# A change to a kernel

A Trainium2 kernel in raw Bass. Each change is traced through the code before it is run; then its result is given, and at the end why.

## The inputs

From the reference program:

~~~python
D_MODEL = 1024
BATCH = 1
SEQ = 1024
DEPTH = 1
GRID_W = 64
CTX_LEN = 256
EPS = 1e-6
HG_HEADS = 4
HG_DIM = 128
HG_WIDTH = HG_HEADS * HG_DIM
CHUNK = 32
ATT_HEADS = 8
ATT_KV_HEADS = 2
HEAD_DIM = 64
ATT_WIDTH = ATT_HEADS * HEAD_DIM
KV_WIDTH = ATT_KV_HEADS * HEAD_DIM
WINDOW = 128
BLOCK = 128
ROPE_THETA = 10000.0
D_FF = ((8 * D_MODEL + 3 * 256 - 1) // (3 * 256)) * 256
CTX_COLS = 3 * HG_WIDTH + 2 * KV_WIDTH
IN_COLS = CTX_COLS + 2 * HG_WIDTH + ATT_WIDTH + 2 * D_MODEL
_first_inputs = first_inputs
_narrow_inputs = first_inputs
N_GROUPS = 4
GROUP_W = D_MODEL // N_GROUPS
MIX_W = N_GROUPS * GROUP_W
SSD_HEAD_DIM = 64
SSD_HEADS = GROUP_W // SSD_HEAD_DIM
SSD_BC_GROUPS = 2
SSD_STATE = 128
SSD_CONV = 3
SSD_CHUNK = 128
SSD_XBC = GROUP_W + 2 * SSD_BC_GROUPS * SSD_STATE
SSD_IN = GROUP_W + SSD_XBC + 2 * SSD_HEADS
NA_HEAD_DIM = 64
NA_HEADS = GROUP_W // NA_HEAD_DIM
NA_KH = 8
NA_KW = 16
NA_QB = 16
NA_KSPAN = 32
NA_IN = 3 * GROUP_W
ML_HEAD_DIM = 64
def setup_inputs(seed=0):
    out = dict(first_inputs(seed))
    for name, value in second_inputs(seed + 1).items():
        if name != "x":
            out[name + "_2"] = value
    return out
def setup_inputs(seed=0):
    import zlib
    import numpy as np
    out = dict(_drawn_inputs(seed))
    spreads = {}
    factors = {'ctx': 3.575,
     'hgrn_lb_logits': 3.073,
     'q_norm_w': 8.0,
     'k_norm_w': 8.0,
     'attn_sinks': 5.25}
    for name, (base, spread) in spreads.items():
        noise = np.random.default_rng([zlib.crc32(name.encode()), seed]).standard_normal(out[name].shape)
        drawn = base * np.exp(spread * noise) if base else spread * noise
        out[name] = jnp.asarray(drawn.astype(out[name].dtype))
    for name, factor in factors.items():
        out[name] = (out[name] * factor).astype(out[name].dtype)
    return out
~~~

## The kernel

This version passes the check below. Parts that the changes do not touch are left out, as marked.

~~~python
import math
from contextlib import ExitStack
import numpy as np
import concourse.bass as bass
from concourse import mybir
F32 = mybir.dt.float32
F32R = mybir.dt.float32r
I32 = mybir.dt.int32
ALU = mybir.AluOpType
ACT = mybir.ActivationFunctionType
AX = mybir.AxisListType
P = 128
# ... lines 13 to 17 left out
HALF = 512
# ... lines 19 to 24 left out
for _name, _w in (
# ... lines 26 to 28 left out
    ("ib", 1), ("fb", 1), ("ml_g", 256), ("hcw", 18), ("hcb", 6), ("hb1", 1), ("hb2", 1), ("hfreq", 2),
# ... lines 30 to 102 left out
        self.big, self.at, self.end = big, at, end
# ... lines 104 to 132 left out
class Program:
# ... lines 134 to 148 left out
        self.ps = ctx.enter_context(nc.psum_tensor("banks", [P, 8, HALF], F32))
# ... lines 150 to 170 left out
        self.vch = self.sem("vector_step")
# ... lines 172 to 199 left out
        at = {n: M_F + 4096 + 2048 * i for i, n in enumerate((
            "b11_low", "b21_low", "b11_high", "b21_high", "b11", "b21", "b12", "t2", "b22", "t3", "b22_high", "b12_high", "b12_low", "b22_low"))}
        raw = {n: self.plain(f"block_{n}", at[n], 4 * HALF)(4, HALF) for n in ("b11", "b21", "b12", "b22", "t2", "t3")}
        raw["t1"], raw["t4"] = raw["b11"], raw["b21"]
        parts = {n: self.rounded(f"block_{n}", at[n], 4 * HALF)(4, HALF) for n in (
            "b11_low", "b21_low", "b11_high", "b21_high", "b22_high", "b12_high", "b12_low", "b22_low")}
# ... lines 206 to 228 left out
    def rounded(self, name, at, n=KT * T):
# ... lines 230 to 237 left out
    def col(self, name, i=0, n=1, parts=P):
        at = PP[name][0] + i
        return self.pp[0:parts, at:at + n]
    def param(self, name, parts=P):
        at, w = PP[name]
# ... lines 243 to 250 left out
        for engine in ("tensor", "scalar", "vector"):
# ... lines 252 to 280 left out
        for engine in ("sync", "tensor", "gpsimd", "vector", "scalar"):
# ... lines 282 to 320 left out
def linear_fm(pg, name, w, ktiles, act, n_tiles, spans, evac, engine, per_group=2, first=None):
# ... lines 322 to 376 left out
    pg.stage(name=name, sync=sync, tensor=tensor, **{engine: read})
# ... lines 378 to 403 left out
    pg.stage(name=name, sync=sync, tensor=tensor, **{engine: read})
# ... lines 405 to 438 left out
        self.pg, self.squares, self.rs = pg, squares, rs
# ... lines 440 to 447 left out
        self.pg.achain(e)(e.activation(v, bank, ACT.Ln, bias=self.pg.eps[:, 0:1], scale=1.0 / D))
        e.activation(v, v, ACT.Exp, scale=-0.5).then_inc(self.rt.sem, 1)
class SplitNorm:
    def __init__(self, pg, scale, shift, high, low, y, rs=None, kept=None):
        self.pg, self.scale, self.shift, self.high, self.low, self.y, self.kept = pg, scale, shift, high, low, y, kept
# ... lines 453 to 482 left out
def linear_split(pg, name, w, evac, act=None, first=None, early=None):
# ... lines 484 to 501 left out
    pg.squares = squares = Squares(pg, [(2 * (i // fills) + t, s) for i, (t, s) in enumerate(place)])
# ... lines 503 to 576 left out
            weights(1)
            early.take(e, 6, early.banks[0])
            early.take(e, 7, early.banks[1])
        if act is not None:
            tiles(4, KT)
        if early is None:
            weights(1)
        for g in range(NG):
            if g + 2 < NG:
                weights(g + 2)
            for q in range(fills):
                i = fills * g + q
                if i == NG * fills - 2:
                    squares.roots.root(e, 0, sum_bank)
                if i == NG * fills - 1:
                    squares.ahead.first_rounded(e, 0, 6)
                e.wait_ge(pg.ps_free, f0 + i + 1)
                squares.square(e, i)
                if i in (NG * fills - 4, NG * fills - 3):
                    squares.ahead.first_weights_high(e, i - (NG * fills - 4))
        squares.ahead.first_rounded(e, 6, KT)
    def vector(e):
        def weights(g):
            if early is not None and not late(g):
                act_split.wait(e, KT)
            for n, c in enumerate(parts(g)):
                high.wait(e, g + 2 if g else n + 1)
                e.tensor_tensor(low_of(g)[:, g % 2, c], pg.slots[(g0 + g) % 2][:, c], SH[:, g % 2, c].bitcast(F32),
                                ALU.subtract).then_inc(split.sem, 1)
        def tiles(a, b):
            for i, k in enumerate(order[a:b], a):
                act_high.wait(e, i + 1)
                e.tensor_tensor(HL[:, k, :], act[:, k, :], HH[:, k, :].bitcast(F32), ALU.subtract).then_inc(act_split.sem, 1)
        if act is not None:
            tiles(0, 4)
        if early is not None:
            act_split.wait(e, 4)
        weights(0)
        if early is not None:
            weights(1)
        elif act is not None:
            tiles(4, KT)
        if early is None:
            weights(1)
        if first:
            first(e)
        if early is not None:
            early.add(e)
            tiles(4, KT)
        e.wait_ge(pg.ps_free, f0)
        for g in range(NG):
            for q in range(fills):
                t, s = place[fills * g + q]
                f = f0 + fills * g + q
                e.wait_ge(pg.ps_full, f + 1)
                evac(e, 2 * g + t, s, pg.ps[:, f % 8, :], (s * HALF, (s + 1) * HALF)).then_inc(pg.ps_free, 1)
                i = fills * g + q
                squares.add(e, i)
                if i in (NG * fills - 4, NG * fills - 3):
                    squares.ahead.first_weights_low(e, i - (NG * fills - 4))
                if i == NG * fills - 2:
                    squares.ahead.first_scaled(e, 0, 6)
            if g + 2 < NG:
                weights(g + 2)
        squares.ahead.first_scaled(e, 6, KT)
    squares.raw_free = lambda e: split.wait(e, NG + 1)
    pg.stage(name=name, sync=sync, tensor=tensor, scalar=scalar, vector=vector)
def filter_network(pg, xs):
    pg.rn_all = pg.perm_left(2 * 256)
    rn = pg.rn_all.rearrange("p (o x) -> p o x", o=2)
    pg.filter_sum, pg.filter_diff = (pg.scratch_dram(f"filter_{n}", P, NCH, 512) for n in ("sum", "diff"))
    win = Mem(pg.big, M_B1 + 6144, M_W1)(NCH, 256)
    m = Mem(pg.big, M_W1 + KT * TC, M_ROOTS)
    feats, e1, e2, e3 = (m(T) for _ in range(4))
    w1, w2, w3 = m(64), m(64), m(1024)
    HT, scr = m(2, 1024), m(2, 1024)
    SUM, DIFF = (v.rearrange("p (a b) -> p a b", a=2) for v in (e2, e3))
    tables, windows = pg.sem("filter_tables_loaded"), pg.sem("filter_window_loaded")
    a_rd, r_rd, s_rd, f_rd, f_cp = (pg.sem(f"hy_{n}") for n in ("layer", "angle", "sine", "filter", "filter_windowed"))
    sq_rd, ss_rd, rt_rd = (pg.shared_sem(f"norm_{n}", c) for n, c in (("squares", NCH), ("sums", NCH), ("roots", 1)))
    d_rd, stored = pg.sem("hy_sum_and_difference"), [pg.sem(f"hy_filter_stored_{n}") for n in range(2)]
    r64 = slice(0, 64)
    wide = lambda v: v.rearrange("p (o x) -> p o x", o=2)
    filter_bank = lambda c: 2 + 2 * ((c + 1) % 2)
    def sync_load(e):
        for dst, src in ((feats[0:HY_F], "hy_feats"), (w1[0:HY_F], "hy_w1"), (w2[0:64], "hy_w2"), (w3[0:64], "hy_w3")):
            e.dma_start(dst, pg.d[src]).then_inc(tables, 16)
        e.dma_start(win, pg.d["hy_window"]).then_inc(windows, 16)
    def sync_store(e):
        for c in range(NCH):
            e.wait_ge(d_rd, c + 1)
            e.dma_start(pg.filter_sum[:, c, :], SUM[:, c % 2, :]).then_inc(stored[c % 2], 16)
            e.dma_start(pg.filter_diff[:, c, :], DIFF[:, c % 2, :]).then_inc(stored[c % 2], 16)
# ... lines 670 to 683 stand in the diff
            if c < NCH:
                if c >= 2:
                    e.wait_ge(f_cp, c - 1)
                for s in range(2):
                    mm = e.matmul(pg.ps[:, filter_bank(c) + s, :], e1[r64, c * P:(c + 1) * P], w3[r64, s * HALF:(s + 1) * HALF],
                                  start=True, stop=True)
                mm.then_inc(f_rd, 1)
            if c:
                sq_rd.wait(e, c)
                for o in range(2):
                    for d in range(2):
                        mm = e.matmul(pg.ps[:, 6 + o, 0:256], pg.ones, scr[:, (c - 1) % 2, 512 * o + 256 * d:512 * o + 256 * d + 256],
                                      start=(c == 1 and d == 0), stop=(c == NCH and d == 1))
                mm.then_inc(ss_rd.sem, 1)
            if c % 2:
# ... lines 699 to 706 stand in the diff
            if c >= 2:
                ss_rd.wait(e, c - 1)
            e.activation(scr[:, c % 2, :], HT[:, c % 2, :], ACT.Square).then_inc(sq_rd.sem, 1)
            yield 3
        xs.roots(e)
        ss_rd.wait(e, NCH)
        e.activation(rn, pg.ps[:, 6:8, 0:256], ACT.Sqrt, bias=pg.eps[:, 0:1]).then_inc(rt_rd.sem, 1)
# ... lines 714 to 728 stand in the diff
                e.wait_ge(f_rd, c + 1)
                if c >= 2:
                    e.wait_ge(d_rd, c - 1)
                for s in range(2):
                    ins = e.tensor_tensor(HT[:, c % 2, s * HALF:(s + 1) * HALF].rearrange("p (d x) -> p d x", d=2),
                                          pg.ps[:, filter_bank(c) + s, :].rearrange("p (d x) -> p d x", d=2),
                                          win[:, c:c + 1, :].to_broadcast([P, 2, 256]), ALU.mult)
                ins.then_inc(f_cp, 1)
            if c:
                n = c - 1
                sq_rd.wait(e, n + 1)
                if n >= 2:
                    e.wait_ge(stored[n % 2], 32 * (n // 2))
                v = HT[:, n % 2, :].rearrange("p (o d x) -> p o d x", o=2, d=2)
                if n == 0:
                    ch(e.memset(v[0:1, :, 1, :], 0.0))
                ch(e.tensor_tensor(wide(SUM[:, n % 2, :]), v[:, :, 0, :], v[:, :, 1, :], ALU.add))
                e.tensor_tensor(wide(DIFF[:, n % 2, :]), v[:, :, 0, :], v[:, :, 1, :], ALU.subtract).then_inc(d_rd, 1)
            if c % 2:
                yield 1
    def vector_after(e):
        rt_rd.wait(e, 1)
        pg.vchain(e)(e.reciprocal(rn, rn))
    pg.filter_after = vector_after
    def vector_stored(e):
        for n in range(2):
            e.wait_ge(stored[n], 16 * NCH)
    return {"stored": vector_stored, "sync_load": sync_load, "sync_store": sync_store, "tensor": tensor, "scalar": scalar, "vector": vector}
class InputSquares:
    def __init__(self, pg):
        self.pg = pg
        x, ctx = pg.x, pg.ctx_raw
        self.tiles = [(s, k, x[:, k, s * HALF:(s + 1) * HALF]) for s in range(2) for k in range(KT)] + [(2, k, ctx[:, k, :]) for k in range(KT)]
        m = Mem(pg.big, M_ROOTS, M_END - 4 * D)
        rs, buf = m(TA), m(HALF)
        self.rs = [rs[:, 0:HALF], rs[:, HALF:T], rs[:, T:TA]]
        self.sums = [pg.spare[:, 0, 0:HALF], pg.spare[:, 0, HALF:T], pg.spare[:, 1, 0:TC]]
        self.buf = [buf, pg.spare[:, 1, TC:TC + HALF]]
        self.squared, self.added = pg.sem("input_squares"), pg.shared_sem("norm_added", 3 * (KT - 1)).sem
        self.summed, self.logs = pg.sem("input_sums"), pg.shared_sem("norm_logs", 3).sem
    def adds_below(self, i):
        return i - -(-i // KT)
    def scalar(self, e):
        e.wait_ge(self.pg.x_loaded, 32)
        for i, (s, k, v) in enumerate(self.tiles):
            a = self.adds_below(i)
            if k and a >= 2:
                e.wait_ge(self.added, a - 1)
            dst = self.buf[a % 2][:, 0:v.shape[-1]] if k else self.sums[s]
            e.activation(dst, v, ACT.Square).then_inc(self.squared, 1)
            yield
    def pool(self, e):
        for i, (s, k, v) in enumerate(self.tiles):
            a = self.adds_below(i)
            if k:
                e.wait_ge(self.squared, i + 1)
                if a:
                    e.wait_ge(self.added, a)
                e.tensor_tensor(self.sums[s], self.sums[s], self.buf[a % 2][:, 0:v.shape[-1]], ALU.add).then_inc(self.added, 1)
    def tensor(self, e):
        e.wait_ge(self.added, 3 * (KT - 1))
        e.wait_ge(self.squared, 3 * KT)
        for s in range(2):
            e.matmul(self.pg.ps[:, 4 + s, :], self.pg.ones, self.sums[s], start=True, stop=True).then_inc(self.summed, 1)
        e.wait_ge(self.logs, 1)
        e.matmul(self.pg.ps[:, 4, 0:TC], self.pg.ones, self.sums[2], start=True, stop=True).then_inc(self.summed, 1)
    def roots(self, e):
        for s in range(3):
            e.wait_ge(self.summed, s + 1)
            w = self.rs[s].shape[-1]
            e.activation(self.rs[s], self.pg.ps[:, 4 + s % 2, 0:w], ACT.Ln, bias=self.pg.eps[:, 0:1], scale=1.0 / D).then_inc(self.logs, 1)
        e.wait_ge(self.logs, 3)
        for s in range(3):
            e.activation(self.rs[s], self.rs[s], ACT.Exp, scale=-0.5)
def modulation_first(pg):
    ng = MOD_FIRST // 2
    f0 = pg.fill
    pg.fill += ng
    m = Mem(pg.big, M_H, M_W1)
    slots, rows = m(ng, 2 * KT * P), m(2 * ng, D)
# ... lines 809 to 837 left out
    pg.input_squares = xs = InputSquares(pg)
# ... lines 839 to 863 left out
    pg.stage(name="modulation_1", sync=in_turn(filt["sync_load"], sync, filt["sync_store"]), tensor=weave(filt["tensor"], tensor),
             gpsimd=xs.pool, scalar=in_turn(lb_exps, weave(filt["scalar"], scalar)),
             vector=in_turn(lb_terms, weave(filt["vector"], vector), lb_bounds, filt["stored"]))
# ... lines 867 to 870 left out
        self.pg, self.gain = pg, gain
# ... lines 872 to 874 left out
        self.bank = pg.ps[:, 6, :]
# ... lines 876 to 882 left out
        pg, squares = self.pg, self.pg.squares
# ... lines 884 to 890 left out
        pg, squares = self.pg, self.pg.squares
# ... lines 892 to 898 left out
        pg = self.pg
# ... lines 900 to 903 left out
        pg.stage(name=name, sync=sync)
        return 16 * len(self.PIECES)
def setup(pg):
    pg.cond_ready = pg.sem("cond_ready")
    const = pg.sem("constants_set")
    pg.x_loaded = pg.sem("x_loaded")
    pg.ctx_raw = Mem(pg.big, M_W1, M_END)(KT, TC)
# ... lines 911 to 916 left out
        ch = pg.vchain(e)
# ... lines 918 to 926 left out
    pg.stage(name="setup", gpsimd=pool, vector=vector, scalar=scalar, tensor=tensor)
    modulation_first(pg)
def bounds(pg):
    pg.lb = pg.perm_left(8)
    pg.one_minus_lb = pg.perm_left(8)
# ... lines 932 to 940 left out
        ch = pg.vchain(e)
# ... lines 942 to 953 left out
        ch = pg.vchain(e)
# ... lines 955 to 962 left out
def modulation_rest(pg, part, at=None):
# ... lines 964 to 997 left out
def window_attention(pg):
# ... lines 999 to 1006 left out
    S = mx_(4, 641)
# ... lines 1008 to 1012 left out
    pg.hgrn_v, pg.v_kept = pg.scratch_dram("hgrn_values", 4, P, TA // P, P), pg.sem("hgrn_values_stored")
    yat = Mem(pg.big, M_YAT, M_YHG)(4, T)
    pg.yat = yat
# ... lines 1016 to 1057 left out
    pg.stage(name="attention_q", sync=q_sync, tensor=q_tensor)
# ... lines 1059 to 1141 left out
    def p_vector(e):
        ch = pg.vchain(e)
        modulations = mod_steps(e)
        ch(e.tensor_scalar(stat[:, 0, 0:1], pg.col("q_norm"), 0.125, None, ALU.mult))
# ... lines 1146 to 1151 left out
        def scale(t):
# ... lines 1153 to 1155 left out
            e.scalar_tensor_tensor(out=v, in0=v, scalar=stat[:, 0, 0:1] if t < 4 else pg.col("k_norm"),
# ... lines 1157 to 1169 left out
    pg.stage(name="attention_rotate", sync=v_sync, gpsimd=in_turn(pool, mod_pool), scalar=p_scalar,
             tensor=weave(p_tensor, v_tensor), vector=p_vector)
# ... lines 1172 to 1233 left out
    def vector(e):
        ch = pg.vchain(e)
        for p in range(N // 2):
            for i in (2 * p, 2 * p + 1):
# ... lines 1238 to 1246 left out
                e.tensor_scalar(nm[:, i:i + 1], mx[:, i:i + 1], pg.col("sink", h), -1.0, ALU.max,
# ... lines 1248 to 1252 left out
    pg.core_at = core_at = pg.at()
    def gpsimd(e):
# ... lines 1255 to 1257 left out
        for i in range(N):
# ... lines 1259 to 1262 left out
            e.tensor_copy(S[:, i % 4, 640:641], pg.col("sink", h)).then_inc(sinks, 1)
# ... lines 1264 to 1288 left out
    pg.stage(name="attention", tensor=tensor, vector=vector, gpsimd=gpsimd, scalar=scalar)
# ... lines 1290 to 1292 left out
        self.pg, self.f0 = pg, f0
# ... lines 1294 to 1324 left out
        at = self.slot(i)
# ... lines 1326 to 1331 left out
        self.pg, self.ring = pg, ring
# ... lines 1333 to 1338 left out
        pg, (i, s) = self.pg, divmod(p, 2)
# ... lines 1340 to 1343 left out
        bank = pg.ps[:, self.bank(p), :]
        e.matmul(bank, w_hi, pg.h1_high[k][:, a:b], start=(k == 0), stop=False)
        e.matmul(bank, w_hi, pg.h1_low[:, k, a:b], start=False, stop=False)
        mm = e.matmul(bank, w_lo, pg.h1_high[k][:, a:b], start=False, stop=(k == KT - 1))
# ... lines 1348 to 1359 left out
def hgrn(pg):
# ... lines 1361 to 1377 left out
    S = m(16, P)
# ... lines 1379 to 1389 left out
    pg.merge_ring = ring = MergeRing(pg, f0)
    pg.merge_gates = mg = MergeGates(pg, ring)
    (f_rd, l_rd, c_rd, n_rd, e_rd, q_rd, t_rd, k_cp, u_rd, s_rd, sc_rd, sm_rd, o_rd, o_cp,
# ... lines 1393 to 1399 left out
    pg.branches_dram = pg.scratch_dram("branch_inputs", KT, P, T)
    pg.branches_kept = pg.sem("branch_inputs_stored")
    pg.heads_kept = [pg.shared_sem("head_outputs_stored_0", 32), Signal(pg.loaded, 32)]
    pg.hgrn_done = done
# ... lines 1404 to 1447 left out
    def tensor(e):
# ... lines 1449 to 1503 left out
        def chunks(h):
            e.wait_ge(v_loaded[h % 2], 16 * (h // 2 + 1))
            e.wait_ge(q_rd, 2 * h + 2)
            for s in range(STEPS):
# ... lines 1508 to 1514 left out
                if 1 <= s <= 2 * NT:
# ... lines 1516 to 1520 left out
                    if E:
                        e.wait_ge(s_rd, E)
# ... lines 1523 to 1537 left out
                if s >= 2:
# ... lines 1539 to 1541 left out
                    if k >= 2:
                        L = 16 * h + u - 4
                        e.wait_ge(sm_rd, L + 1)
                        e.wait_ge(s_rd, 20 * h + u + 1)
# ... lines 1546 to 1664 left out
    def vector(e):
        ch = pg.vchain(e)
# ... lines 1667 to 1678 left out
        def gated(h):
            y_turned.wait(e, h + 1)
            for s in range(2):
                half = slice(s * HALF, (s + 1) * HALF)
                g = G[:, h % 2, half]
                ins = e.scalar_tensor_tensor(out=g, in0=pg.ps[:, s, :], scalar=pg.col("hg_norm"), in1=g,
# ... lines 1685 to 1700 left out
        for h in range(HEADS):
# ... lines 1702 to 1727 left out
            for s in range(2 * NT + 1):
                if s < 2 * NT:
# ... lines 1730 to 1735 left out
                    if E:
                        e.wait_ge(s_rd, E)
                    for n in range(4):
# ... lines 1739 to 1746 left out
                        else:
                            ins.then_inc(s_rd, 1)
# ... lines 1749 to 1773 left out
    pg.stage(name="hgrn", gpsimd=pool, sync=sync, tensor=tensor, scalar=scalar, vector=vector)
# ... lines 1775 to 1790 left out
    pg.merge_ring_0_used = lambda e: ring.used(e, ring.ALL - 3)
    pg.merge_full = lambda e: ring.used(e, ring.ALL - 1)
# ... lines 1793 to 1907 left out
    pg.stage(name="merge", gpsimd=pool, tensor=tensor, scalar=scalar, vector=vector)
# ... lines 1909 to 1932 left out
        self.pg, self.w, self.scale, self.shift, self.hidden, self.x_kept = pg, w_gu, scale, shift, hidden, x_kept
# ... lines 1934 to 2042 left out
        at = 4 * (n - DIRECT)
# ... lines 2044 to 2052 left out
        pg = self.pg
# ... lines 2054 to 2073 left out
        pg = self.pg
# ... lines 2075 to 2083 left out
        pg = self.pg
# ... lines 2085 to 2118 left out
        bank = self.bank(n, i)
# ... lines 2120 to 2182 left out
        pg = self.pg
# ... lines 2184 to 2211 left out
        at = 4 * (n // 2)
# ... lines 2213 to 2222 left out
        pg = self.pg
# ... lines 2224 to 2236 left out
        pg = self.pg
# ... lines 2238 to 2248 left out
        pg = self.pg
# ... lines 2250 to 2260 left out
        pg = self.pg
# ... lines 2262 to 2314 left out
        pg = self.pg
# ... lines 2316 to 2380 left out
def ffn(pg, name, w_gu, w_down, gate, scale, shift, mod=None, spill=None):
# ... lines 2382 to 2385 left out
    pg.squares = squares = Squares(pg, [(i % KT, i // KT) for i in range(2 * KT)])
# ... lines 2387 to 2533 left out
    pg.stage(name=name, sync=sync, gpsimd=pool, tensor=tensor, scalar=scalar, vector=vector)
# ... lines 2535 to 2541 left out
    pg.squares = squares = Squares(pg, [(t, 0) for t in range(KT)] + [(t, 1) for t in (*top_tiles, *low_tiles)])
# ... lines 2543 to 2801 left out
    pg.stage(name=name, sync=sync, gpsimd=pool, tensor=tensor, scalar=scalar, vector=vector)
    pg.together(name, 2)
def block_1(pg):
    pg.x_kept, pg.kept = pg.scratch_dram("x_kept", P, KT, T), [pg.sem(f"x_kept_{s}") for s in range(2)]
# ... lines 2806 to 2813 left out
NCH = T // C2
TWO_SPANS = [(0, HALF), (HALF, T)]
HY_F = 33
TURN_HI = 6.28125
TURN_LO = 2.0 * math.pi - TURN_HI
ROUND = 1.5 * 2.0 ** 23
# ... lines 2820 to 2853 left out
        ch(e.scalar_tensor_tensor(out=v, in0=v, scalar=0.0, in1=a3, op0=ALU.max, op1=ALU.add))
# ... lines 2855 to 2868 left out
def convolve(pg, e, ch, u, out, w, b, tile):
    n = 6
    ch(e.tensor_scalar(out, u[:, 1:T + 1], pg.col(w, n + tile), pg.col(b, tile), ALU.mult, ALU.add))
    ch(e.scalar_tensor_tensor(out=out, in0=u[:, 0:T], scalar=pg.col(w, tile), in1=out, op0=ALU.mult, op1=ALU.add))
    return e.scalar_tensor_tensor(out=out, in0=u[:, 2:T + 2], scalar=pg.col(w, 2 * n + tile), in1=out,
# ... lines 2874 to 2911 left out
class Projections:
# ... lines 2913 to 3061 left out
    def scalar(self, e, a, b):
# ... lines 3063 to 3065 left out
        for p in range(a, b):
# ... lines 3067 to 3077 left out
            if name == "rows":
                e.activation(m.DTr[:, half], bank[0:64], ACT.Identity, bias=pg.col("dt_bias", parts=64))
# ... lines 3080 to 3092 left out
            if p == 3:
                self.sp.scalar_exp(e)
                e.activation(m.small[0:64, 0:1], pg.col("a_log", parts=64), ACT.Exp).then_inc(self.decay, 1)
# ... lines 3096 to 3188 left out
def ssd(pg, m):
# ... lines 3190 to 3246 left out
    w_rd, u_rd, s_rd = (pg.shared_sem(f"chunk_{n}", len(order)) for n in ("weighted", "updates", "states"))
    def tensor(e):
        for n, (s, d, c) in enumerate(order):
            w_rd.wait(e, n + 1)
            if n >= 2:
                s_rd.wait(e, n - 1)
# ... lines 3253 to 3257 left out
    def vector(e):
# ... lines 3259 to 3261 left out
        for n in range(len(order) + 2):
# ... lines 3263 to 3267 left out
            if n >= 2:
# ... lines 3269 to 3274 left out
                e.tensor_tensor(ST[:, d, nx, :], ST[:, d, nx, :], pg.ps[:, n % 2, 0:256], ALU.add).then_inc(s_rd.sem, 1)
                s_rd.wait(e, n - 1)
# ... lines 3277 to 3373 left out
def neighbourhood(pg, proj):
# ... lines 3375 to 3508 left out
    def vector(e):
# ... lines 3510 to 3512 left out
        for t in range(2):
            ch(e.scalar_tensor_tensor(out=y[:, 2 + t, :], in0=y[:, 2 + t, :], scalar=pg.col("na_g", t), in1=rr,
                                      op0=ALU.mult, op1=ALU.mult))
    return [attention, {"name": "na_norm", "tensor": tensor, "vector": vector, "scalar": scalar}], pool
def mlstm(pg, proj):
# ... lines 3518 to 3576 left out
    def vector(e):
# ... lines 3578 to 3581 left out
        ch(e.tensor_scalar(NB, NB, pg.col("fb", parts=64), -1.0, ALU.add, ALU.mult))
        ch(e.tensor_scalar(LI, LI, pg.col("ib", parts=64), None, ALU.add))
# ... lines 3584 to 3674 left out
    w_rd, u_rd, s_rd = (pg.shared_sem(f"chunk_{n}", len(order)) for n in ("weighted", "updates", "states"))
    def tensor(e):
        for n, (s, d, c) in enumerate(order):
            w_rd.wait(e, n + 1)
            if n >= 2:
                s_rd.wait(e, n - 1)
# ... lines 3681 to 3685 left out
    def vector(e):
# ... lines 3687 to 3689 left out
        for n in range(len(order) + 2):
# ... lines 3691 to 3695 left out
            if n >= 2:
# ... lines 3697 to 3704 left out
                ins.then_inc(s_rd.sem, 1)
                s_rd.wait(e, n - 1)
# ... lines 3707 to 3823 left out
class Hyena:
# ... lines 3825 to 3924 left out
    def conv_vector(self, e):
# ... lines 3926 to 3930 left out
        for t in range(6):
            out = self.XC[:, t, :]
            e.wait_ge(self.middle_tap, t + 1)
            ch(e.scalar_tensor_tensor(out=out, in0=U[:, t, 0:T], scalar=pg.col("hcw", t), in1=out, op0=ALU.mult, op1=ALU.add))
            e.scalar_tensor_tensor(out=out, in0=U[:, t, 2:T + 2], scalar=pg.col("hcw", 12 + t), in1=out, op0=ALU.mult,
# ... lines 3936 to 3954 left out
    def conv_scalar(self, e):
        pg = self.pg
        e.wait_ge(self.u_loaded, 16)
        for t in range(6):
            e.activation(self.XC[:, t, :], self.U[:, t, 1:T + 1], ACT.Identity, bias=pg.col("hcb", t),
                         scale=pg.col("hcw", 6 + t)).then_inc(self.middle_tap, 1)
# ... lines 3961 to 4155 left out
def block_2(pg):
# ... lines 4157 to 4251 left out
    pg.last_norm = LastNorm(pg, lambda k: pg.col("final_g", k))
    pg.stored = pg.sem("output_stored")
    pg.stored_all = pg.last_norm.stage("norm_final", pg.stored)
def block_2_layout(l0, o, gu):
# ... lines 4256 to 4287 left out
    bands = (HY_F - 1) // 2
    tt = np.linspace(0.0, 1.0, T, dtype=f)
    ff = np.linspace(1e-4, bands - 1, bands, dtype=f)
    ang = (f(2.0 * math.pi) * (np.arange(T, dtype=f) / f(T))[:, None] * ff[None]).astype(f)
# ... lines 4292 to 4294 left out
    deltas = np.abs(np.linspace(math.log(1e-2) / 1.5, math.log(1e-2) / 0.3, 256, dtype=f))
    o["hy_window"] = np.exp(-tt[:, None] * deltas[None]).astype(f)[order].reshape(NCH, P, 256).transpose(1, 0, 2)
    turns = (order[:, None] * n[None, 0:T // 2]) % (2 * T) * (np.pi / T)
# ... lines 4298 to 4383 left out
def lay_out(i):
# ... lines 4385 to 4443 left out
    put("hb1", column(np.concatenate([l0["hy_b1_2"], pad])))
    put("hb2", column(np.concatenate([l0["hy_b2_2"], pad])))
    put("hfreq", column(np.stack([np.concatenate([l0["hy_freq_2"][n], pad]) for n in range(2)])))
# ... lines 4447 to 4462 left out
~~~

## The check

Each version is built for the chip and then run in the instruction-level simulator with its race detector on. The run must end, and the outputs must be finite and agree with the reference within bounds. A version can fail by a data race, a semaphore race, a deadlock, NaN or inf, wrong values, a read of memory that it has not written, or a refusal by the build. The simulator fills memory that was never written with NaN and refuses most reads of bytes that still belong to an earlier tile.

## Change 1, to the kernel above

~~~diff
--- before.py
+++ after.py
@@ -670,14 +670,14 @@
     def tensor(e):
         e.wait_ge(tables, 64)
         for layer in range(2):
-            if layer:
-                e.wait_ge(s_rd, 1)
             for s in range(2):
-                mm = e.matmul(pg.ps[0:64, 4 + s, :], w1[0:HY_F] if layer == 0 else w2[r64],
-                              (feats[0:HY_F] if layer == 0 else e1[r64])[:, s * HALF:(s + 1) * HALF], start=True, stop=True)
-            mm.then_inc(a_rd, 1)
-        e.wait_ge(s_rd, 2)
+                if layer:
+                    e.wait_ge(s_rd, s + 1)
+                e.matmul(pg.ps[0:64, 4 + s, :], w1[0:HY_F] if layer == 0 else w2[r64],
+                         (feats[0:HY_F] if layer == 0 else e1[r64])[:, s * HALF:(s + 1) * HALF], start=True, stop=True).then_inc(a_rd, 1)
         for c in range(NCH + 1):
+            if c in (0, NCH // 2):
+                e.wait_ge(s_rd, 3 + c // (NCH // 2))
             if c == NCH:
                 e.wait_ge(f_cp, NCH)
                 xs.tensor(e)
@@ -699,8 +699,10 @@
                 yield 1
     def scalar(e):
         for layer in range(2):
-            e.wait_ge(r_rd, layer + 1)
-            e.activation(e1[r64], e2[r64], ACT.Sin).then_inc(s_rd, 1)
+            for s in range(2):
+                at = slice(s * HALF, (s + 1) * HALF)
+                e.wait_ge(r_rd, 2 * layer + s + 1)
+                e.activation(e1[r64][:, at], e2[r64][:, at], ACT.Sin).then_inc(s_rd, 1)
         yield 1
         for c in range(NCH):
             e.wait_ge(f_cp, c + 1)
@@ -714,15 +716,17 @@
     def vector(e):
         ch = pg.vchain(e)
         for layer in range(2):
-            e.wait_ge(a_rd, layer + 1)
-            x, k = e2[r64], e3[r64]
-            ch(e.tensor_scalar(x, pg.ps[r64, 4:6, :].rearrange("p a b -> p (a b)"), pg.col("hb1" if layer == 0 else "hb2", parts=64),
-                               pg.col("hfreq", layer, parts=64), ALU.add, ALU.mult))
-            ch(e.tensor_scalar(k, x, 1.0 / (2.0 * math.pi), ROUND, ALU.mult, ALU.add))
-            ch(e.tensor_scalar(k, k, -ROUND, None, ALU.add))
-            ch(e.scalar_tensor_tensor(out=x, in0=k, scalar=-TURN_HI, in1=x, op0=ALU.mult, op1=ALU.add))
-            ch(e.scalar_tensor_tensor(out=x, in0=k, scalar=-TURN_LO, in1=x, op0=ALU.mult, op1=ALU.add))
-            e.tensor_scalar(x, x, 3.1415925, -3.1415925, ALU.min, ALU.max).then_inc(r_rd, 1)
+            for s in range(2):
+                at = slice(s * HALF, (s + 1) * HALF)
+                e.wait_ge(a_rd, 2 * layer + s + 1)
+                x, k = e2[r64][:, at], e3[r64][:, at]
+                ch(e.tensor_scalar(x, pg.ps[r64, 4 + s, :], pg.col("hb1" if layer == 0 else "hb2", parts=64),
+                                   pg.col("hfreq", layer, parts=64), ALU.add, ALU.mult))
+                ch(e.tensor_scalar(k, x, 1.0 / (2.0 * math.pi), ROUND, ALU.mult, ALU.add))
+                ch(e.tensor_scalar(k, k, -ROUND, None, ALU.add))
+                ch(e.scalar_tensor_tensor(out=x, in0=k, scalar=-TURN_HI, in1=x, op0=ALU.mult, op1=ALU.add))
+                ch(e.scalar_tensor_tensor(out=x, in0=k, scalar=-TURN_LO, in1=x, op0=ALU.mult, op1=ALU.add))
+                e.tensor_scalar(x, x, 3.1415925, -3.1415925, ALU.min, ALU.max).then_inc(r_rd, 1)
         e.wait_ge(windows, 16)
         for c in range(NCH + 1):
             if c < NCH:
~~~

### Trace

1. The diff, hunk by hunk.
 - Tensor: the two layer matmuls per layer now each increment `a_rd`. Layer 1 waits `s_rd >= s + 1` per half. The `s_rd >= 2` wait before the chunk loop becomes a wait of 3 at c = 0 and `3 + c // (NCH // 2)` at c = NCH // 2. Banks 4 and 5 and e1 are touched.
 - Scalar: one Sin per layer becomes one per 512-column half, waiting `r_rd >= 2 * layer + s + 1` and incrementing `s_rd`. e1 and e2 are touched.
 - Vector: the range-reduction chain runs per half, waiting `a_rd >= 2 * layer + s + 1` and reading one bank, `pg.ps[r64, 4 + s, :]`. e2 and e3 halves are touched.

2. Sizes. e1 is `m(T)`, T = 1024, and the chunk loop reads `e1[r64, c * P:(c + 1) * P]` with P = 128. With chunks covering T, NCH is 8, so `c in (0, NCH // 2)` is c = 0 and c = 4, with waits 3 and 4. Chunks 0 to 3 read columns 0 to 511 and chunks 4 to 7 read 512 to 1023. On e1 alone the waits match the halves. The C2 definition is left out, but the slices by P and HALF agree with this.

3. Semaphore totals. `a_rd` goes to 4 by four matmuls; vector waits 1, 2, 3, 4. `r_rd` goes to 4; scalar waits 1, 2, 3, 4. `s_rd` goes to 4; tensor waits 1, 2, then 3, 4. Each semaphore has one incrementing engine, in program order, and every wait is reachable: matmuls 1 and 2 need only the tables, halves 1 and 2 follow, then 3 and 4. No cycle forms among these three.

4. Does layer 1's matmul overwrite a bank still being read? Matmul 3 (layer 1, s = 0) writes bank 4 after `s_rd >= 1`. That Sin followed `r_rd` 1, which vector issued after the `ch` steps that read bank 4. Matmul 4 writes bank 5 after `s_rd >= 2`, which likewise follows the vector read of bank 5 for layer 0. Both are ordered.

5. Are e1 and e2 safe between layers? Sin 3 writes e1 half 0, which matmul 3 reads; Sin 3 waits `r_rd >= 3`, behind vector's `a_rd >= 3`, behind completion of matmul 3. Sin 4 has the same cover through `a_rd` 4. Vector rewrites e2 half 0 in layer 1 only after `a_rd` 3, hence after Sin 1 has read it. Half 1 goes through `a_rd` 4 and Sin 2. Those hand-overs hold.

6. Operand shapes. `pg.ps[r64, 4 + s, :]` is [64, 512], as is `e2[r64][:, at]`; the old rearrange of two banks is no longer needed. One PSUM input to VectorE, and scalars of one value per partition: legal. Each matmul still writes one bank of 512 fp32.

7. Next, the banks of the chunk loop: `filter_bank = lambda c: 2 + 2 * ((c + 1) % 2)`. At c = 0 this is 2 + 2 * 1 = 4; at c = 1 it is 2; at c = 2 it is 4 again. The loop `for s in range(2)` writes `pg.ps[:, filter_bank(c) + s, :]`, so chunk 0 writes banks 4 and 5, the same banks as the layer results.

8. Which wait stands before chunk 0's write of bank 5? Only `s_rd >= 3`; the `f_cp` wait needs `c >= 2`, and `if c:` skips the sums wait. There is no yield between the layer loop and chunk 0 either. `s_rd` 3 is layer 1, half 0. It follows `r_rd` 3, the last op of vector's layer 1, s = 0 block.

9. When does vector read bank 5 for layer 1? In its next block: `e.wait_ge(a_rd, 4)`, then `ch(e.tensor_scalar(x, pg.ps[r64, 4 + s, :], ...` with s = 1. That instruction comes after the one that increments `r_rd` to 3, so reaching `r_rd` 3 and `s_rd` 3 says nothing about it. The wait that would cover it is `s_rd >= 4`, which tensor does not meet until c = 4. In the old code `s_rd >= 2` stood before chunk 0 and covered the single read of both banks.

10. Does another path order the pair? PE program order puts chunk 0 after matmul 4, but that orders writer with writer, not vector's read. Vector's `f_rd` wait comes after its own layer blocks and guards vector against tensor, not the reverse. None of the printed lines orders the two.

11. The overlap is also likely in time. After `r_rd` 3, scalar runs Sin 3 over 512 columns while vector starts its bank 5 read; the moment `s_rd` reaches 3, PE writes bank 4 and then bank 5. Matmul 4 needs only Sin 2, so it may or may not be long done. The Trainium skill states that a TensorE write and a VectorE read of one bank and quadrant at once raise `PSUM_COLLISION`, and that hardware does not arbitrate. If the matmul wins outright, filter products replace the layer 1 sums on partitions 0 to 63.

12. Bank 4 at chunk 0: its last layer read is vector's s = 0 block, before `r_rd` 3, so `s_rd >= 3` does cover it. Only bank 5 is exposed.

13. The remaining reuse: SUM and DIFF view e2 and e3, with slot c % 2 over one 512-column half. `SUM[:, 0]` is first written at vector's c = 1, after f_rd and `sq_rd`. The Square increments behind `sq_rd` come after Sin 4 on ScalarE, a strict FIFO queue, so e2 has been read by then. e3 is read and written by vector alone before that, in chained steps. These stand.

14. Weighing: counts, e1, e2, e3 and bank 4 are covered. Bank 5 at chunk 0 is not: a TensorE write and a VectorE read on the same 64 partitions have no ordering on any schedule, so the race detector should report it before any wrong value is compared. Expected failure: a data race on PSUM bank 5.

Verdict before the run: it fails with a data race (chance of passing: 4 in 100).

### Result

The version failed with a data race.

~~~text
PsumBankConflict: PSUM bank conflict (core 0): PE WRITE(banks) and the earlier DVE READ(banks) both use PSUM bank 5, partitions 0-31, and nothing orders them: the earlier instruction is DVE instruction #28 and engine PE is only synchronized with DVE instructions through #27.
Prior Instruction I-22010 : DVE TensorScalarPtr wait:S[hy_layer]>=4 out=[dt.float32@work_set+23040:[[36224, 64], [1, 512]]] in=[dt.float32@banks_set+2560:[[4096, 64], [1, 512]], dt.float32@parameters_set+742:[[2560, 64], [1, 1]], dt.float32@parameters_set+744:[[2560, 64], [1, 1]]] op0=AluOpType.add reverse0=False op1=AluOpType.mult reverse1=False apply_transpose=False is_tensor_scalar_addr=False is_scalar_tensor_tensor=False is_tensor_tensor_scan=False negate_second_output=False  update:S[vector_step]++1
Current Instruction I-2572 :  PE Matmult out=[dt.float32@banks_set+2560:[[4096, 128], [1, 512]]] in=[dt.float32@work_set+25216:[[36224, 64], [1, 512]], dt.float32@work_set+21504:[[36224, 64], [1, 128]]] start_tensor_calc=True stop_tensor_calc=True tile_size=(64, 128) tile_position=(0, 0)  update:S[hy_filter]++1
~~~

## Trying a fix

Steps 8 and 9 found this. I-2572 is chunk 0's `s = 1` matmul into bank 5. DVE #28, I-22010, waiting `hy_layer` 4, is layer 1's second bank read. PE needs an order behind it; `r_rd` 4 supplies that without waiting for the last Sin.

~~~diff
--- before.py
+++ after.py
@@ -686,4 +686,6 @@
                     e.wait_ge(f_cp, c - 1)
                 for s in range(2):
+                    if c == 0 and s:
+                        e.wait_ge(r_rd, 4)
                     mm = e.matmul(pg.ps[:, filter_bank(c) + s, :], e1[r64, c * P:(c + 1) * P], w3[r64, s * HALF:(s + 1) * HALF],
                                   start=True, stop=True)
~~~

The fourth `r_rd` increment follows vector's chained read of bank 5, so chunk 0's second matmul is ordered behind it. It needs only layer matmuls already issued, so no cycle forms. All four increments are counted, and `s_rd` 4 still guards the upper half of e1 at chunk 4. The remaining risk is a fault in the left-out weave or chain helpers that the first message hid; it looks small. Chance of passing: 93 in 100.

The patched version passed the check.

The run confirms that the wait orders chunk 0's second matmul behind vector's last bank 5 read; the patched version was not run on a chip. It cures the fault and keeps the split. The wait asks slightly more than the read needs, since `r_rd` 4 ends the whole six-instruction chain, so that matmul is also ordered behind the chain's later steps. `e.wait_ge(s_rd, 4)` there would also order it, behind the last Sin too.

## Why change 1 failed

The deciding rule, in the message and on the Trainium skill's PSUM page, is that two engines on one bank and quadrant need ordering. In the passing kernel one Sin per layer and `e.wait_ge(s_rd, 2)` put the one read of both banks before chunk 0. That page reports `PSUM_COLLISION` and wrong data when accesses overlap, so a run on a chip could end with both; the version was not run on one.

The trace in hindsight. Steps 7 to 9 decided it, and they hold: the banks of chunk 0, the only new wait before it and the place of vector's last bank read. The message names that pair.

Step 2 rests on the left-out C2 definition and says so. Step 11's timing ("likely") is a guess that no run shows; the message reports missing order, not overlap. Step 12's clearing of bank 4 fits both the message, which names bank 5, and the patched version, which passed with no new wait before the bank 4 write.

To carry over. When one hand-over is split into halves, check for each later writer of the memory involved that some order puts it behind the last reader of all that it writes, and not only behind the producer of the data it reads. Between engines in PSUM, count that memory by bank and quadrant.
